# A change to a kernel

A Trainium2 kernel in Tile. Each change is traced through the code before it is run; then its result is given, and at the end why.

## The inputs

From the reference program:

~~~python
D_MODEL = 1024
BATCH = 1
SEQ = 512
DEPTH = 1
SSD_EXPAND = 2
D_INNER = SSD_EXPAND * D_MODEL
SSD_HEAD_DIM = 64
SSD_HEADS = D_INNER // SSD_HEAD_DIM
SSD_GROUPS = 8
D_STATE = 128
SSD_CONV = 4
SSD_CHUNK = 128
SSD_CONV_DIM = D_INNER + 2 * SSD_GROUPS * D_STATE
SSD_NORM_GROUP = D_INNER // SSD_GROUPS
ATTN_WINDOWS = (128, 512, 2048)
ATTN_DILATIONS = (1, 4, 16)
ATTN_N_GROUPS = 3
ATTN_HEADS_PER_GROUP = 8
ATTN_HEAD_DIM = 64
ATTN_BLOCK = 128
ATTN_WIDTH = ATTN_N_GROUPS * ATTN_HEADS_PER_GROUP * ATTN_HEAD_DIM
ATTN_OUT = ATTN_HEADS_PER_GROUP * ATTN_HEAD_DIM
D_FF = 2816
FFN_CONV = 3
EPS = 1e-6
IN_WIDTHS = (D_INNER, SSD_CONV_DIM, SSD_HEADS, ATTN_WIDTH, ATTN_WIDTH, ATTN_WIDTH, D_MODEL, D_MODEL)
IN_SPLITS = tuple(sum(IN_WIDTHS[:i + 1]) for i in range(len(IN_WIDTHS) - 1))
D_IN_PROJ = sum(IN_WIDTHS)
kernel_name = 'hybrid_ssd_dilated_attn_block'
_drawn_inputs = setup_inputs
def setup_inputs(seed: int = 0) -> dict:
    key = jax.random.key(seed)
    ks = jax.random.split(key, 20)
    f32 = jnp.float32
    def dense(k, shape, fan_in):
        return jax.random.normal(k, shape, f32) * fan_in ** -0.5
    def gain(k, shape):
        return 1.0 + 0.05 * jax.random.normal(k, shape, f32)
    x = jax.random.normal(ks[0], (BATCH, SEQ, D_MODEL), f32)
    norm1_g = gain(ks[1], (DEPTH, D_MODEL))
    w_in = dense(ks[2], (DEPTH, D_MODEL, D_IN_PROJ), D_MODEL)
    ssd_conv_w = dense(ks[3], (DEPTH, SSD_CONV, SSD_CONV_DIM), SSD_CONV)
    ssd_conv_b = 0.02 * jax.random.normal(ks[4], (DEPTH, SSD_CONV_DIM), f32)
    dt0 = jnp.exp(jax.random.uniform(ks[5], (DEPTH, SSD_HEADS), f32, math.log(1e-3), math.log(1e-1)))
    dt_bias = dt0 + jnp.log(-jnp.expm1(-dt0))
    a_log = jnp.log(jax.random.uniform(ks[6], (DEPTH, SSD_HEADS), f32, 1.0, 16.0))
    d_skip = 1.0 + 0.1 * jax.random.normal(ks[7], (DEPTH, SSD_HEADS), f32)
    ssd_norm_g = gain(ks[8], (DEPTH, D_INNER))
    w_ssd_proj = dense(ks[9], (DEPTH, D_INNER, D_MODEL), D_INNER)
    q_norm_g = gain(ks[10], (DEPTH, ATTN_HEAD_DIM))
    k_norm_g = gain(ks[11], (DEPTH, ATTN_HEAD_DIM))
    w_attn_proj = dense(ks[12], (DEPTH, ATTN_OUT, D_MODEL), ATTN_OUT)
    w_out = dense(ks[13], (DEPTH, D_MODEL, D_MODEL), D_MODEL)
    norm2_g = gain(ks[14], (DEPTH, D_MODEL))
    w_up = dense(ks[15], (DEPTH, D_MODEL, 2 * D_FF), D_MODEL)
    ffn_conv_w = dense(ks[16], (DEPTH, FFN_CONV, 2 * D_FF), FFN_CONV)
    ffn_conv_b = 0.02 * jax.random.normal(ks[17], (DEPTH, 2 * D_FF), f32)
    w_down = dense(ks[18], (DEPTH, D_FF, D_MODEL), D_FF)
    return {'x': x, 'norm1_g': norm1_g, 'w_in': w_in, 'ssd_conv_w': ssd_conv_w, 'ssd_conv_b': ssd_conv_b,
            'dt_bias': dt_bias, 'a_log': a_log, 'd_skip': d_skip, 'ssd_norm_g': ssd_norm_g,
            'w_ssd_proj': w_ssd_proj, 'q_norm_g': q_norm_g, 'k_norm_g': k_norm_g,
            'w_attn_proj': w_attn_proj, 'w_out': w_out, 'norm2_g': norm2_g, 'w_up': w_up,
            'ffn_conv_w': ffn_conv_w, 'ffn_conv_b': ffn_conv_b, 'w_down': w_down}
def setup_inputs(seed=0):
    import zlib
    import numpy as np
    out = dict(_drawn_inputs(seed))
    spreads = {}
    factors = {'ssd_conv_b': 3.782, 'q_norm_g': 8.0, 'k_norm_g': 8.0, 'ffn_conv_b': 4.343}
    for name, (base, spread) in spreads.items():
        noise = np.random.default_rng([zlib.crc32(name.encode()), seed]).standard_normal(out[name].shape)
        drawn = base * np.exp(spread * noise) if base else spread * noise
        out[name] = __import__('jax').numpy.asarray(drawn.astype(out[name].dtype))
    for name, factor in factors.items():
        out[name] = (out[name] * factor).astype(out[name].dtype)
    return out
~~~

## The kernel

This version passes the check below.

~~~python
from contextlib import ExitStack
import concourse.bass as bass
import concourse.tile as tile
from concourse import mybir
from concourse.masks import make_identity
from concourse._compat import with_exitstack
F32 = mybir.dt.float32
F32R = mybir.dt.float32r
AF = mybir.ActivationFunctionType
ALU = mybir.AluOpType
AX = mybir.AxisListType
PSUM = bass.MemoryType.PSUM
DRAM = bass.MemoryType.DRAM
P = 128
S = 512
NT = S // P
D = 1024
KD = D // P
EPS = 1e-6
NEG = -1.0e30
LAG = 2
ORDERED = lambda E: {E.PE, E.Activation, E.DVE}
Z0, XS0, B0, C0, DT0 = 0, 2048, 4096, 5120, 6144
Q0, K0, V0, GS0, GA0 = 6176, 7712, 9248, 10784, 11808
DFF = 2816
NF = DFF // P
@with_exitstack
def kernel_body(
    ctx: ExitStack,
    tc: tile.TileContext,
    x, norm1_g, w_in, ssd_conv_w, ssd_conv_b, dt_bias, a_log, d_skip, ssd_norm_g,
    w_ssd_proj, q_norm_g, k_norm_g, w_attn_proj, w_out, norm2_g, w_up,
    ffn_conv_w, ffn_conv_b, w_down, out,
):
    nc = tc.nc
    x, out = x[0], out[0]
    w_in, w_ssd_proj, w_attn_proj, w_out, w_up, w_down = (
        w[0] for w in (w_in, w_ssd_proj, w_attn_proj, w_out, w_up, w_down))
    def stt(o, a, s, b, op0, op1):
        nc.vector.scalar_tensor_tensor(o, a, s, b, op0=op0, op1=op1)
    def pool(name, side="left", bufs=1):
        return tc.tile_pool(name=name, bufs=bufs, side=side, reuse_waits="tile")
    cp = ctx.enter_context(pool("const"))
    wp = ctx.enter_context(pool("weights"))
    pp = ctx.enter_context(tc.tile_pool(name="psum", bufs=1, space=PSUM))
    dp = ctx.enter_context(tc.tile_pool(name="dram", bufs=1, space=DRAM))
    def bank(tag, name):
        return pp.tile([P, 512], F32, tag=tag, name=name, bufs={"mm": 4, "tr": 2, "aux": 2}[tag])
    def chan_piece(w, c0, n, k0=0, nk=KD):
        return w[k0 * P:(k0 + nk) * P, c0:c0 + n].rearrange("(k p) c -> p k c", p=P)
    pieces = []
    for g in range(3):
        for c0 in (V0, Q0, K0):
            pieces += [chan_piece(w_in, c0 + g * 512, 512, k, 2) for k in range(0, KD, 2)]
    for g in range(8):
        pieces += [chan_piece(w_in, c, P) for c in (
            B0 + g * P, C0 + g * P, XS0 + g * 256, XS0 + g * 256 + P, Z0 + g * 256, Z0 + g * 256 + P)]
    pieces += [chan_piece(w_in, c0 + m * P, P) for c0 in (GS0, GA0) for m in range(KD)]
    pieces += [chan_piece(w_attn_proj, m * 256, 256, 0, 4) for m in range(4)]
    pieces += [chan_piece(w_ssd_proj, m * 512, 512, k, 2) for m in range(2) for k in range(0, 16, 2)]
    pieces += [chan_piece(w_out, n * 512, 512, k, 2) for n in range(2) for k in range(0, KD, 2)]
    pieces += [chan_piece(w_up, i * DFF + m * P, P) for m in range(NF) for i in range(2)]
    pieces += [chan_piece(w_down, n * 512, 512, k, 2) for n in range(2) for k in range(0, NF, 2)]
    made = []
    used = [0]
    def make_piece():
        n = len(made)
        if n == len(pieces):
            return
        src = pieces[n]
        shape = [P, src.shape[1], src.shape[2]]
        raw = wp.tile(shape, F32, tag="raw", name=f"raw{n}", bufs=3)
        nc.sync.dma_start(raw, src)
        hi = wp.tile(shape, F32R, tag="whi", name=f"whi{n}", bufs=3)
        lo = wp.tile(shape, F32R, tag="wlo", name=f"wlo{n}", bufs=3)
        nc.scalar.copy(hi, raw)
        nc.vector.tensor_sub(lo, raw, hi.bitcast(F32))
        made.append((hi, lo))
    def next_piece(ahead=1):
        i = used[0]
        used[0] += 1
        while len(made) < min(i + 1 + ahead, len(pieces)):
            make_piece()
        return made[i]
    sides = []
    def tick():
        for s in list(sides):
            if s[1] > 0:
                s[1] -= 1
                continue
            try:
                s[1] = (next(s[0]) or 1) - 1
            except StopIteration:
                sides.remove(s)
    def start(gen, wait=0):
        sides.append([gen, wait])
    def finish():
        while sides:
            tick()
    def mm_chan(ps, w, xh, xl, c=0, n=P, nk=KD, t0=0, nt=S, ticks=True):
        hi, lo = w
        i, total = 0, 3 * nk
        for a, b in ((hi, xh), (hi, xl), (lo, xh)):
            for k in range(nk):
                nc.tensor.matmul(ps[:, t0:t0 + nt], a[:, k, c:c + n], b[:, k, t0:t0 + nt],
                                 start=(i == 0), stop=(i == total - 1))
                i += 1
                if ticks and i == 12 and total > 12:
                    tick()
    ET = mybir.EngineType
    ctx.enter_context(tc.manual_schedule(engines=ORDERED(ET)))
    ident = cp.tile([P, P], F32, tag="ident", name="ident")
    make_identity(nc, ident)
    ones = cp.tile([P, P], F32, tag="ones", name="ones")
    nc.vector.memset(ones, 1.0)
    nhalf = cp.tile([P, 1], F32, tag="nhalf", name="nhalf")
    nc.vector.memset(nhalf, -0.5)
    epsb = cp.tile([P, 1], F32, tag="epsb", name="epsb")
    nc.vector.memset(epsb, EPS)
    triu = cp.tile([P, P], F32, tag="triu", name="triu")
    nc.gpsimd.affine_select(out=triu, in_=ones, pattern=[[1, P]], compare_op=ALU.is_ge,
                            fill=0.0, base=0, channel_multiplier=-1)
    tril = cp.tile([P, P], F32, tag="tril", name="tril")
    nc.gpsimd.affine_select(out=tril, in_=ones, pattern=[[-1, P]], compare_op=ALU.is_ge,
                            fill=0.0, base=0, channel_multiplier=1)
    sc = cp.tile([P, 368], F32, tag="sc", name="sc")
    CW, CB, GS, FB, FW = 0, 128, 168, 192, 236
    qkg = cp.tile([P, 2], F32, tag="qkg", name="qkg")
    dsk = cp.tile([P, 16], F32, tag="dsk", name="dsk")
    acs = cp.tile([P, NT, 32], F32, tag="acs", name="acs")
    dtt = cp.tile([P, NT, 32], F32, tag="dtt", name="dtt")
    dtd = cp.tile([P, NT, 32], F32, tag="dtd", name="dtd")
    cdec = cp.tile([P, NT, 32], F32, tag="cdec", name="cdec")
    wdh = cp.tile([P, KD, 32], F32R, tag="wdh", name="wdh")
    wdl = cp.tile([P, KD, 32], F32R, tag="wdl", name="wdl")
    scr_a = dp.tile([32, S], F32, tag="scr_a", name="scr_a")
    scr_e = dp.tile([32, S], F32, tag="scr_e", name="scr_e")
    stat = dp.tile([S, 3, 16], F32, tag="stat", name="stat")
    scr_v = dp.tile([8, S], F32, tag="scr_v", name="scr_v")
    scr_r = dp.tile([8, S], F32, tag="scr_r", name="scr_r")
    scr_f = dp.tile([24, S], F32, tag="scr_f", name="scr_f")
    comb_cm = pool("comb")
    comb = comb_cm.__enter__()
    hT_cm = pool("hT")
    hT = hT_cm.__enter__()
    hh = hT.tile([P, KD, S], F32R, tag="hh", name="hh")
    hl = hT.tile([P, KD, S], F32R, tag="hl", name="hl")
    ap_cm = pool("attn_out", side="right")
    ap = ap_cm.__enter__()
    ah = ap.tile([P, 4, S], F32R, tag="ah", name="ah")
    al = ap.tile([P, 4, S], F32R, tag="al", name="al")
    yp_cm = pool("ssd_y", side="right")
    yp = yp_cm.__enter__()
    ysb = yp.tile([P, 16, S], F32, tag="ysb", name="ysb")
    def wide(b):
        return ysb[:, b:b + 2, :].rearrange("p a b -> p (a b)")
    def rstd(ss, rs, n):
        nc.vector.tensor_scalar(ss, ss, 1.0 / n, EPS, op0=ALU.mult, op1=ALU.add)
        nc.gpsimd.tensor_tensor(rs, ss, nhalf.broadcast_to(tuple(ss.shape)) if ss.shape[1] > 1 else nhalf, op=ALU.pow)
    def transpose_split(hn, t, name, oh, ol):
        for half in range(2):
            ps = bank("tr", f"tr_{name}{t}_{half}")
            for k in range(4):
                kk = half * 4 + k
                nc.tensor.transpose(ps[:, k * P:(k + 1) * P], hn[:, kk * P:(kk + 1) * P], ident)
            p3 = ps.rearrange("p (k t) -> p k t", k=4)
            o = (slice(None), slice(half * 4, half * 4 + 4), slice(t * P, (t + 1) * P))
            nc.scalar.copy(oh[o], p3)
            nc.vector.tensor_sub(ol[o], p3, oh[o].bitcast(F32))
    gbr = ysb[0:1, 14:16, :].rearrange("p a b -> p (a b)")
    nc.sync.dma_start(wide(0), x[0:P, :])
    nc.sync.dma_start(gbr, norm1_g)
    nc.sync.dma_start(wide(2), x[P:2 * P, :])
    make_piece()
    for t in range(2, NT):
        nc.sync.dma_start(wide(2 * t), x[t * P:(t + 1) * P, :])
    gb1 = []
    for i in range(2):
        ps = bank("aux", f"ps_gb{i}")
        nc.tensor.matmul(ps, ones[0:1, :], gbr[:, i * 512:(i + 1) * 512], start=True, stop=True)
        gb1.append(ps)
    for t in range(NT):
        xt, hn = wide(2 * t), wide(8 + 2 * (t % 2))
        ss = cp.tile([P, 1], F32, tag="ss", name=f"ss_{t}", bufs=4)
        rs = cp.tile([P, 1], F32, tag="rs", name=f"rs_{t}", bufs=4)
        nc.scalar.activation(wide(12), xt, AF.Square, accum_out=ss)
        rstd(ss, rs, D)
        for i in range(2):
            c = slice(i * 512, (i + 1) * 512)
            stt(hn[:, c], xt[:, c], rs, gb1[i], ALU.mult, ALU.mult)
        transpose_split(hn, t, "x", hh, hl)
    def params():
        r1, r2, r3, r4 = (ysb[:n, 12, i * P:(i + 1) * P] for i, n in enumerate((128, 108, 88, 44)))
        nc.sync.dma_start(r1, ssd_conv_w[0].rearrange("k (b p) -> (k b) p", p=P))
        o = 0
        for v, n in ((ssd_conv_b, 32), (norm1_g, 8), (ssd_norm_g, 16), (norm2_g, 8), (ffn_conv_b, 44)):
            nc.sync.dma_start(r2[o:o + n, :], v[0].rearrange("(b p) -> b p", p=P))
            o += n
        nc.sync.dma_start(r3, ffn_conv_w[0, 0:2].rearrange("k (b p) -> (k b) p", p=P))
        nc.sync.dma_start(r4, ffn_conv_w[0, 2].rearrange("(b p) -> b p", p=P))
        for j, v in enumerate((q_norm_g, k_norm_g)):
            for i in range(2):
                nc.sync.dma_start(qkg[i * 64:(i + 1) * 64, j:j + 1], v[0].unsqueeze(1))
        nc.vector.tensor_scalar(qkg[:, 0:1], qkg[:, 0:1], 0.125, None, op0=ALU.mult)
        for i in range(2):
            nc.sync.dma_start(dsk[i * 64:(i + 1) * 64, :],
                              d_skip[0].rearrange("(b i) -> i b", i=2)[i].partition_broadcast(64))
        yield 3
        ps = bank("tr", "ps_sc")
        o = 0
        for r, n in ((r1, 128), (r2, 108), (r3, 88), (r4, 44)):
            nc.tensor.transpose(ps[:, o:o + n], r, ident[:n, :n])
            o += n
        nc.vector.tensor_copy(sc, ps[:, :368])
    def time_steps():
        def small(i):
            return ysb[:, 13, i * P:(i + 1) * P] if i < 4 else ysb[:, 15, (i - 4) * P:(i - 3) * P]
        wdt = ysb[:, 14, 0:256].rearrange("p (k c) -> p k c", k=KD)
        nc.sync.dma_start(wdt, chan_piece(w_in, DT0, 32))
        dtb = cp.tile([32, 1], F32, tag="dtb", name="dtb")
        nc.sync.dma_start(dtb, dt_bias[0].unsqueeze(1))
        abc = cp.tile([P, 32], F32, tag="abc", name="abc")
        nc.sync.dma_start(abc, a_log[0].partition_broadcast(P))
        yield 2
        nc.scalar.copy(wdh, wdt)
        nc.vector.tensor_sub(wdl, wdt, wdh.bitcast(F32))
        nc.scalar.activation(abc, abc, AF.Exp)
        yield 1
        ps = bank("aux", "ps_dt")
        mm_chan(ps[:32, :], (wdh, wdl), hh, hl, n=32, ticks=False)
        dtr = ysb[0:32, 12, :]
        nc.scalar.activation(dtr, ps[:32, :], AF.Identity, bias=dtb, scale=1.0)
        yield 1
        ps = bank("aux", "ps_dtT")
        for c in range(NT):
            nc.tensor.transpose(ps[:, c * 32:(c + 1) * 32], dtr[:, c * P:(c + 1) * P], ident[:32, :32])
        v, e, r, s_, s2, h = (small(i) for i in range(6))
        nc.vector.tensor_copy(v, ps[:, :P])
        stt(e, v, -1.0, v, ALU.mult, ALU.max)
        nc.scalar.activation(e, e, AF.Exp, scale=-1.0)
        yield 1
        nc.vector.tensor_scalar(r, e, 2.0, None, op0=ALU.add)
        nc.vector.reciprocal(r, r)
        nc.vector.tensor_mul(s_, e, r)
        nc.vector.tensor_mul(s2, s_, s_)
        nc.vector.tensor_scalar(h, s2, 1.0 / 17, None, op0=ALU.mult)
        yield 1
        for d in (15, 13, 11, 9, 7, 5, 3):
            stt(h, h, 1.0 / d, s2, ALU.add, ALU.mult)
        stt(h, h, 1.0, s_, ALU.add, ALU.mult)
        yield 1
        nc.vector.tensor_scalar(v, v, 0.0, None, op0=ALU.max)
        dt2 = dtt.rearrange("p c h -> p (c h)")
        stt(dt2, h, 2.0, v, ALU.mult, ALU.add)
        av = small(6)
        stt(av.rearrange("p (c h) -> p c h", c=NT), dtt, -1.0, abc.unsqueeze(1).broadcast_to((P, NT, 32)),
            ALU.mult, ALU.mult)
        yield 1
        ps = bank("aux", "ps_acs")
        nc.tensor.matmul(ps[:, 0:P], triu, av, start=True, stop=True)
        nc.tensor.matmul(ps[:, P:2 * P], ones, av, start=True, stop=True)
        acs2 = acs.rearrange("p c h -> p (c h)")
        nc.vector.tensor_copy(acs2, ps[:, 0:P])
        nc.scalar.activation(cdec.rearrange("p c h -> p (c h)"), ps[:, P:2 * P], AF.Exp)
        dd, ea = small(1), small(2)
        nc.vector.tensor_sub(dd, ps[:, P:2 * P], acs2)
        nc.vector.tensor_scalar(dd, dd, 0.0, None, op0=ALU.min)
        nc.scalar.activation(dd, dd, AF.Exp)
        nc.vector.tensor_mul(dtd.rearrange("p c h -> p (c h)"), dt2, dd)
        nc.scalar.activation(ea, acs2, AF.Exp)
        yield 2
        ps = bank("aux", "ps_acsT")
        nc.tensor.transpose(ps[:, 0:P], acs2, ident)
        nc.tensor.transpose(ps[:, P:2 * P], ea, ident)
        at = ysb[:, 14, 256:512].rearrange("p (j l) -> p j l", j=2)
        nc.vector.tensor_copy(at, ps[:, :2 * P].rearrange("p (j l) -> p j l", j=2))
        for j, scr in enumerate((scr_a, scr_e)):
            for c in range(NT):
                nc.sync.dma_start(scr[:, c * P:(c + 1) * P], at[c * 32:(c + 1) * 32, j, :])
    start(params())
    start(time_steps(), 6)
    aa_cm = pool("attn_a", side="right")
    aa = aa_cm.__enter__()
    ab_cm = pool("attn_b", side="right")
    ab = ab_cm.__enter__()
    mneg = aa.tile([P, 3, P], F32, tag="mneg", name="mneg")
    for j, src in enumerate((triu, tril)):
        nc.vector.tensor_scalar(mneg[:, j, :], src, -NEG, NEG, op0=ALU.mult, op1=ALU.add)
    res4 = aa.tile([P, 4], F32, tag="res4", name="res4")
    nc.vector.reduce_sum(res4, ident.rearrange("p (a b) -> p b a", b=4), axis=AX.X)
    nc.vector.tensor_mul(mneg[:, 2, :].rearrange("p (a b) -> p a b", b=4),
                         tril.rearrange("p (a b) -> p a b", b=4),
                         res4.unsqueeze(1).broadcast_to((P, 32, 4)))
    nc.vector.tensor_scalar(mneg[:, 2, :], mneg[:, 2, :], -NEG, NEG, op0=ALU.mult, op1=ALU.add)
    kz = aa.tile([P, 4, 2, S], F32, tag="kz", name="kz")
    nc.gpsimd.memset(kz[64:128, :, 0, :], 0.0)
    nc.gpsimd.memset(kz[0:64, :, 1, :], 0.0)
    vts = [(aa, ab)[i].tile([P, NT, 512], F32, tag=f"vt{i}", name=f"vt{i}") for i in range(2)]
    qts = [(aa, ab)[i].tile([P, 4, S], F32, tag=f"qt{i}", name=f"qt{i}") for i in range(2)]
    sts = [comb.tile([P, NT, 2, 8], F32, tag=f"st{g}", name=f"st{g}") for g in range(3)]
    def tok(g, k, b, h):
        if g == 0:
            return h[:, k, b * P:(b + 1) * P]
        return h[:, k, :].rearrange("p (i q) -> p q i", q=4)[:, b, :]
    def proj_tok(g, name, fin):
        pss = [bank("mm", f"ps_{name}{b}") for b in range(NT)]
        for kq in range(4):
            hi, lo = next_piece()
            for b in range(NT):
                for j, (w, xx) in enumerate(((hi, hh), (hi, hl), (lo, hh))):
                    for k in range(2):
                        nc.tensor.matmul(pss[b], tok(g, kq * 2 + k, b, xx), w[:, k, :],
                                         start=(kq == 0 and j == 0 and k == 0),
                                         stop=(kq == 3 and j == 2 and k == 1))
                if kq == 3:
                    fin(b, pss[b])
                if b % 2:
                    tick()
    def norm_heads(which, g, b, ps):
        nm = f"{which}_{g}_{b}"
        qr = ab.tile([P, 512], F32, tag="qr", name=f"qr{nm}", bufs=4)
        nc.scalar.copy(qr, ps)
        sq = ab.tile([P, 512], F32, tag="qsq", name=f"qsq{nm}", bufs=1)
        nc.scalar.activation(sq, qr, AF.Square)
        ss = ab.tile([P, 8], F32, tag="qss", name=f"qss{nm}", bufs=4)
        nc.vector.reduce_sum(ss, sq.rearrange("p (h d) -> p h d", h=8), axis=AX.X)
        rs = ab.tile([P, 8], F32, tag="qrs", name=f"qrs{nm}", bufs=4)
        rstd(ss, rs, 64)
        def later():
            q3 = qr.rearrange("p (h d) -> p h d", h=8)
            nc.vector.tensor_mul(q3, q3, rs.unsqueeze(2).broadcast_to((P, 8, 64)))
            yield 1
            ps = bank("tr", f"ps_tq{nm}")
            for j in range(4):
                nc.tensor.transpose(ps[:, j * P:(j + 1) * P], qr[:, j * P:(j + 1) * P], ident)
            p3 = ps.rearrange("p (j t) -> p j t", j=4)
            bs = slice(b * P, (b + 1) * P)
            if which == 0:
                nc.scalar.activation(qts[g % 2][:, :, bs], p3, AF.Copy, scale=qkg[:, 0:1])
            else:
                nc.scalar.activation(kz[0:64, :, 0, bs], p3[0:64], AF.Copy, scale=qkg[0:64, 1:2])
                nc.vector.tensor_scalar(kz[64:128, :, 1, bs], p3[64:128], qkg[64:128, 1:2], None, op0=ALU.mult)
        start(later(), 1)
    pv = {}
    def chain(g, j, b, nb):
        nm = f"{g}_{j}_{b}"
        qt, vt, st = qts[g % 2], vts[g % 2], sts[g]
        nk = 2 if (g == 0 and b > 0) else 1
        n = nk * P
        k0 = (b - nk + 1) * P
        w = nb * 2 * n
        ps = bank("aux", f"ps_s{nm}")
        for i in range(nb):
            nc.tensor.matmul(ps[:, i * 2 * n:(i + 1) * 2 * n], qt[:, j, (b + i) * P:(b + i + 1) * P],
                             kz[:, j, :, k0 + i * P:k0 + i * P + n], start=True, stop=True)
        s = aa.tile([P, 512], F32, tag="s", name=f"s{nm}", bufs=3)
        s3 = s[:, :w].rearrange("p (r k) -> p r k", k=n)
        mk = mneg[:, 2] if g == 2 else mneg[:, 2 - nk:2].rearrange("p a k -> p (a k)")
        nc.vector.tensor_add(s3, ps[:, :w].rearrange("p (r k) -> p r k", k=n),
                             mk.unsqueeze(1).broadcast_to((P, 2 * nb, n)))
        top = aa.tile([P, 4], F32, tag="top", name=f"top{nm}", bufs=3)
        nc.vector.reduce_max(top[:, :2 * nb], s3, axis=AX.X)
        neg = aa.tile([P, 4], F32, tag="neg", name=f"neg{nm}", bufs=3)
        nc.vector.tensor_scalar(neg[:, :2 * nb], top[:, :2 * nb], -1.0, None, op0=ALU.mult)
        nc.vector.tensor_copy(st[:, b:b + nb, 0, 2 * j:2 * j + 2],
                              top[:, :2 * nb].rearrange("p (b h) -> p b h", h=2))
        for i in range(nb):
            for h in range(2):
                nc.scalar.activation(s3[:, 2 * i + h], s3[:, 2 * i + h], AF.Exp, bias=neg[:, 2 * i + h:2 * i + h + 1],
                                     accum_out=st[:, b + i, 1, 2 * j + h:2 * j + h + 1])
        yield LAG
        pst = bank("tr", f"ps_pt{nm}")
        for o in range(0, w, P):
            nc.tensor.transpose(pst[:, o:o + P], s[:, o:o + P], ident)
        pt = aa.tile([P, 512], F32, tag="pt", name=f"pt{nm}", bufs=2)
        if b % 2:
            nc.scalar.copy(pt[:, :w], pst[:, :w])
        else:
            nc.vector.tensor_copy(pt[:, :w], pst[:, :w])
        yield 1
        if b == 0:
            pv[g, j] = bank("aux", f"ps_pv{g}_{j}")
        pso = pv[g, j]
        for i in range(nb):
            for h in range(2):
                for kb in range(nk):
                    o = ((i * 2 + h) * nk + kb) * P
                    nc.tensor.matmul(pso[h * 64:(h + 1) * 64, (b + i) * P:(b + i + 1) * P],
                                     vt[:, b + i - nk + 1 + kb, (2 * j + h) * 64:(2 * j + h + 1) * 64],
                                     pt[:, o:o + P], start=(kb == 0), stop=(kb == nk - 1))
        if b + nb == NT:
            o = ysb[:, 4 + 4 * g + j, :]
            if g == 0:
                nc.vector.tensor_copy(o, pso)
            else:
                nc.vector.tensor_copy(o.rearrange("p (i q) -> p q i", q=4), pso.rearrange("p (q i) -> p q i", q=4))
            if j == 3:
                for c in range(NT):
                    dst = (stat[c * P:(c + 1) * P, g, :] if g == 0 else
                           stat.rearrange("(i q) g s -> q i g s", q=4)[c, :, g, :])
                    nc.sync.dma_start(dst, st[:, c].rearrange("p a h -> p (a h)"))
                if g == 2:
                    start(combine(), 1)
    def launch(g):
        nb = 1 if g == 0 else 2
        for j in range(4):
            for b in range(0, NT, nb):
                start(chain(g, j, b, nb))
                yield 1
    def combine():
        st = comb.tile([P, NT, 3, 2, 8], F32, tag="cst", name="cst")
        nc.sync.dma_start(st, stat.rearrange("(t p) g (a h) -> p t g a h", p=P, a=2))
        yield 2
        mx = comb.tile([P, NT, 8], F32, tag="mx", name="mx")
        nc.vector.tensor_max(mx, st[:, :, 0, 0, :], st[:, :, 1, 0, :])
        nc.vector.tensor_max(mx, mx, st[:, :, 2, 0, :])
        f = comb.tile([P, NT, 3, 8], F32, tag="f", name="f")
        for g in range(3):
            nc.vector.tensor_sub(f[:, :, g, :], st[:, :, g, 0, :], mx)
        nc.scalar.activation(f, f, AF.Exp)
        den = comb.tile([P, NT, 8], F32, tag="den", name="den")
        tmp = comb.tile([P, NT, 3, 8], F32, tag="tmp", name="tmp")
        for g in range(3):
            nc.vector.tensor_mul(tmp[:, :, g, :], f[:, :, g, :], st[:, :, g, 1, :])
        nc.vector.tensor_add(den, tmp[:, :, 0, :], tmp[:, :, 1, :])
        nc.vector.tensor_add(den, den, tmp[:, :, 2, :])
        nc.vector.reciprocal(den, den)
        for g in range(3):
            nc.vector.tensor_mul(f[:, :, g, :], f[:, :, g, :], den)
        yield 1
        ps = bank("tr", "ps_fT")
        for t in range(NT):
            nc.tensor.transpose(ps[:24, t * P:(t + 1) * P], f[:, t].rearrange("p g h -> p (g h)"), ident)
        ft = comb.tile([24, S], F32, tag="ft", name="ft")
        nc.vector.tensor_copy(ft, ps[:24, :])
        nc.sync.dma_start(scr_f, ft)
        yield 2
        fbs = {}
        def load(j, g):
            fbs[j, g] = comb.tile([P, S], F32, tag="fb", name=f"fb{j}_{g}", bufs=3)
            for i in range(2):
                r = g * 8 + 2 * j + i
                nc.sync.dma_start(fbs[j, g][i * 64:(i + 1) * 64, :], scr_f[r, :].partition_broadcast(64))
        for g in range(3):
            load(0, g)
        yield 2
        for j in range(4):
            acc = ysb[:, 4 + j, :]
            for g in range(3):
                num = ysb[:, 4 + 4 * g + j, :]
                nc.vector.tensor_mul(num, num, fbs[j, g])
                if g > 0:
                    nc.vector.tensor_add(acc, acc, num)
                if j < 3:
                    load(j + 1, g)
            nc.scalar.copy(ah[:, j, :], acc)
            yield 1
            nc.vector.tensor_sub(al[:, j, :], acc, ah[:, j, :].bitcast(F32))
            yield 1
    for g in range(3):
        proj_tok(g, f"v{g}_", lambda b, ps: nc.scalar.copy(vts[g % 2][:, b, :], ps))
        for which in (0, 1):
            proj_tok(g, f"qk{which}{g}_", lambda b, ps: norm_heads(which, g, b, ps))
        start(launch(g), 4)
    sa_cm = pool("ssd_a")
    late = {}
    def conv4(ps, blk, acc):
        nc.scalar.activation(acc, ps, AF.Identity, bias=sc[:, CB + blk:CB + blk + 1],
                             scale=sc[:, CW + 96 + blk:CW + 97 + blk])
        for sh in (1, 2, 3):
            i = CW + (3 - sh) * 32 + blk
            stt(acc[:, sh:], ps[:, :S - sh], sc[:, i:i + 1], acc[:, sh:], ALU.mult, ALU.add)
    decay = {}
    def load_decay(g):
        if g < 8:
            hs = slice(4 * g, 4 * g + 4)
            bc = late["b"].tile([P, 4, S], F32, tag="bc", name=f"bc_{g}", bufs=2)
            nc.sync.dma_start(bc, scr_a[hs, :].partition_broadcast(P))
            eb = late["b"].tile([P, 2, S], F32, tag="eb", name=f"eb_{g}", bufs=2)
            for i in range(2):
                nc.sync.dma_start(eb[i * 64:(i + 1) * 64],
                                  scr_e[hs, :].rearrange("(b i) l -> i b l", i=2)[i].partition_broadcast(64))
            decay[g] = bc, eb
    def ssd_side(g, bct, xst, zs, at):
        sp = late["b"]
        def T(tag, shape, bufs=1):
            return sp.tile(shape, F32, tag=tag, name=f"{tag}_{g}", bufs=bufs)
        hs = slice(4 * g, 4 * g + 4)
        mt, eb = decay[g]
        m4 = mt.rearrange("p h (c l) -> p h c l", c=NT)
        nc.vector.tensor_sub(m4, acs[:, :, hs].rearrange("p c h -> p h c").unsqueeze(3).broadcast_to((P, 4, NT, P)), m4)
        yield 1
        nc.scalar.activation(mt, mt, AF.Relu)
        nc.scalar.activation(mt, mt, AF.Exp, scale=-1.0)
        yield at["cb"]
        cbm = T("cbm", [P, NT, P])
        ps = bank("aux", f"ps_cb{g}")
        for c in range(NT):
            cs = slice(c * P, (c + 1) * P)
            nc.tensor.matmul(ps[:, cs], bct[:, 0, cs], bct[:, 1, cs], start=True, stop=True)
        nc.vector.tensor_mul(cbm, ps.rearrange("p (c l) -> p c l", c=NT),
                             triu.unsqueeze(1).broadcast_to((P, NT, P)))
        btok = T("btok", [P, 3, P])
        ps = bank("tr", f"ps_bt{g}")
        for c in range(3):
            nc.tensor.transpose(ps[:, c * P:(c + 1) * P], bct[:, 0, c * P:(c + 1) * P], ident)
        nc.scalar.copy(btok.rearrange("p c n -> p (c n)"), ps[:, :3 * P])
        yield 1
        nc.vector.tensor_mul(m4, m4, cbm.unsqueeze(1).broadcast_to((P, 4, NT, P)))
        yield at["x"]
        xdt = T("xdt", [P, NT, 4, 64])
        xdc = T("xdc", [P, 3, 4, 64])
        for hf in range(2):
            ps = bank("tr", f"ps_xt{g}_{hf}")
            for c in range(2):
                for j in range(2):
                    o = c * 256 + j * P
                    t0 = (2 * hf + c) * P
                    nc.tensor.transpose(ps[:, o:o + P], xst[:, j, t0:t0 + P], ident)
            p4 = ps.rearrange("p (c h d) -> p c h d", c=2, h=4)
            cc = slice(2 * hf, 2 * hf + 2)
            nc.vector.tensor_mul(xdt[:, cc], p4, dtt[:, cc, hs].unsqueeze(3).broadcast_to((P, 2, 4, 64)))
            n = 2 - hf
            cc = slice(2 * hf, 2 * hf + n)
            nc.vector.tensor_mul(xdc[:, cc], p4[:, :n], dtd[:, cc, hs].unsqueeze(3).broadcast_to((P, n, 4, 64)))
            yield 1
        prev = T("prev", [P, 3, 4, 64])
        for c in range(3):
            ps = bank("aux", f"ps_st{g}_{c}")
            nc.tensor.matmul(ps[:, :256], btok[:, c, :], xdc[:, c].rearrange("p h d -> p (h d)"),
                             start=True, stop=True)
            p3 = ps[:, :256].rearrange("p (h d) -> p h d", h=4)
            if c == 0:
                nc.vector.tensor_copy(prev[:, 0], p3)
            else:
                nc.vector.tensor_mul(prev[:, c], prev[:, c - 1],
                                     cdec[:, c, hs].unsqueeze(2).broadcast_to((P, 4, 64)))
                nc.vector.tensor_add(prev[:, c], prev[:, c], p3)
        yield at["y"]
        sq = T("sq", [P, 2, S])
        for j in range(2):
            b = 2 * g + j
            y = ysb[:, b, :]
            psy = bank("aux", f"ps_y{g}_{j}")
            for c in range(NT):
                cs = slice(c * P, (c + 1) * P)
                for i in range(2):
                    nc.tensor.matmul(psy[i * 64:(i + 1) * 64, cs], xdt[:, c, 2 * j + i, :],
                                     mt[:, 2 * j + i, cs], start=True, stop=True)
            pso = bank("aux", f"ps_o{g}_{j}")
            for c in range(1, NT):
                cs = slice(c * P, (c + 1) * P)
                nc.tensor.matmul(pso[:, cs], prev[:, c - 1, 2 * j:2 * j + 2, :].rearrange("p h d -> p (h d)"),
                                 bct[:, 1, cs], start=True, stop=True)
            stt(y, xst[:, j, :], dsk[:, b:b + 1], psy, ALU.mult, ALU.add)
            nc.vector.tensor_mul(sq[:, j, P:], pso[:, P:], eb[:, j, P:])
            nc.vector.tensor_add(y[:, P:], y[:, P:], sq[:, j, P:])
            nc.vector.tensor_mul(y, y, zs[:, j, :])
            nc.scalar.activation(sq[:, j, :], y, AF.Square)
            yield 2 - j
        load_decay(g + 2)
        nc.gpsimd.tensor_add(sq[:, 0, :], sq[:, 0, :], sq[:, 1, :])
        yield 2
        ps = bank("aux", f"ps_n{g}")
        nc.tensor.matmul(ps[0:1, :], ones[:, 0:1], sq[:, 0, :], start=True, stop=True)
        vv = T("vv", [1, S])
        nc.scalar.activation(vv, ps[0:1, :], AF.Identity, bias=epsb[0:1], scale=1.0 / 256)
        nc.sync.dma_start(scr_v[g], vv)
        yield 2
        rv = T("rv", [P, NT], 2)
        nc.sync.dma_start(rv, scr_v[g].rearrange("(p c) -> p c", c=NT))
        yield 2
        nc.gpsimd.tensor_tensor(rv, rv, nhalf.broadcast_to((P, NT)), op=ALU.pow)
        nc.sync.dma_start(scr_r[g].rearrange("(p c) -> p c", c=NT), rv)
    def silus(*tiles):
        for o in tiles:
            nc.scalar.activation(o, o, AF.Silu)
        yield 1
    normal = {"cb": 5, "x": 2, "y": 2}
    tiles = {}
    def branch_tiles(g):
        tiles[g] = [late["a"].tile([P, 2, S], F32, tag=t, name=f"{t}_{g}", bufs=2) for t in ("bct", "xst", "zs")]
    for g in range(8):
        if g > 0:
            branch_tiles(g)
        if g > 1:
            side = ssd_side(g, *tiles[g], normal if g > 2 else {"cb": 1, "x": 1, "y": 2})
            start(side, 0 if g > 2 else 6)
        banks = []
        for i in range(6):
            w = next_piece()
            banks.append(bank("mm", f"ps_ssd{g}_{i}"))
            mm_chan(banks[i], w, hh, hl)
            if (g, i) == (0, 1):
                ab_cm.__exit__(None, None, None)
                late["a"] = sa_cm.__enter__()
                branch_tiles(0)
            if (g, i) != (0, 0):
                bct, xst, zs = tiles[g]
                for k in ((0, 1) if (g, i) == (0, 1) else (i,)):
                    if k < 2:
                        conv4(banks[k], 16 + 8 * k + g, bct[:, k, :])
                    elif k < 4:
                        conv4(banks[k], 2 * g + k - 2, xst[:, k - 2, :])
                    else:
                        nc.scalar.copy(zs[:, k - 4, :], banks[k])
            if i % 2 and g > 0:
                start(silus(tiles[g][i // 2]), 1)
            tick()
            if (g, i) == (1, 1):
                assert not any(s[0].__name__ in ("chain", "launch") for s in sides)
                aa_cm.__exit__(None, None, None)
                sb_cm = pool("ssd_b", side="right")
                late["b"] = sb_cm.__enter__()
                load_decay(0)
                load_decay(1)
                start(ssd_side(0, *tiles[0], {"cb": 1, "x": 1, "y": 1}), 1)
                start(ssd_side(1, *tiles[1], {"cb": 5, "x": 2, "y": 1}), 2)
                start(silus(*tiles[0]), 1)
    def gate(m, o):
        w = next_piece()
        ps = bank("mm", f"ps_gate{m}")
        mm_chan(ps, w, hh, hl)
        nc.scalar.activation(o, ps, AF.Sigmoid)
        tick()
    early = [late["a"].tile([P, 2, S], F32, tag=t, name=f"{t}_gate", bufs=2) for t in ("bct", "xst", "zs")]
    for m in range(6):
        gate(m, early[m // 2][:, m % 2, :])
    finish()
    sb_cm.__exit__(None, None, None)
    gp_cm = pool("gates", side="right")
    gp = gp_cm.__enter__()
    gt = gp.tile([P, 16, S], F32, tag="gt", name="gt")
    for i in range(3):
        nc.gpsimd.tensor_copy(gt[:, 2 * i:2 * i + 2, :], early[i])
    sa_cm.__exit__(None, None, None)
    for m in range(6, 16):
        if m < 14:
            g = m - 6
            rr = gp.tile([P, S], F32, tag="rr", name=f"rr{g}", bufs=2)
            nc.sync.dma_start(rr, scr_r[g].partition_broadcast(P))
            for b in (2 * g, 2 * g + 1):
                stt(ysb[:, b, :], ysb[:, b, :], sc[:, GS + b:GS + b + 1], rr, ALU.mult, ALU.mult)
        gate(m, gt[:, m, :])
    for m2 in range(4):
        w = next_piece()
        for j in range(2):
            m = 2 * m2 + j
            ps = bank("mm", f"ps_ap{m}")
            mm_chan(ps, w, ah, al, c=j * P, nk=4)
            nc.vector.tensor_mul(gt[:, 8 + m, :], gt[:, 8 + m, :], ps)
    hT_cm.__exit__(None, None, None)
    comb_cm.__exit__(None, None, None)
    mp_cm = pool("merged")
    mp = mp_cm.__enter__()
    mh = mp.tile([P, KD, S], F32R, tag="mh", name="mh")
    ml = mp.tile([P, KD, S], F32R, tag="ml", name="ml")
    with pool("ysplit") as sp:
        splits = {}
        def split_y(n):
            if n not in splits and n < 16:
                splits[n] = []
                for k in range(2):
                    b = (n % 8) * 2 + k
                    yh = sp.tile([P, S], F32R, tag="yh", name=f"yh{n}_{k}", bufs=6)
                    yl = sp.tile([P, S], F32R, tag="yl", name=f"yl{n}_{k}", bufs=6)
                    nc.scalar.copy(yh, ysb[:, b, :])
                    nc.vector.tensor_sub(yl, ysb[:, b, :], yh.bitcast(F32))
                    splits[n].append((yh, yl))
            return splits.get(n)
        for m4 in range(2):
            pss = [bank("mm", f"ps_sp{m4}_{j}") for j in range(4)]
            for k2 in range(8):
                hi, lo = next_piece()
                ys = split_y(8 * m4 + k2)
                split_y(8 * m4 + k2 + 1)
                for j in range(4):
                    cs = slice(j * P, (j + 1) * P)
                    for i, (w, xi) in enumerate(((hi, 0), (hi, 1), (lo, 0))):
                        for k in range(2):
                            nc.tensor.matmul(pss[j], w[:, k, cs], ys[k][xi],
                                             start=(k2 == 0 and i == 0 and k == 0),
                                             stop=(k2 == 7 and i == 2 and k == 1))
            for j in range(4):
                m = m4 * 4 + j
                nc.vector.tensor_mul(gt[:, m, :], gt[:, m, :], pss[j])
                nc.vector.tensor_add(gt[:, m, :], gt[:, m, :], gt[:, 8 + m, :])
                nc.scalar.copy(mh[:, m, :], gt[:, m, :])
                nc.vector.tensor_sub(ml[:, m, :], gt[:, m, :], mh[:, m, :].bitcast(F32))
    gp_cm.__exit__(None, None, None)
    yp_cm.__exit__(None, None, None)
    ap_cm.__exit__(None, None, None)
    x1_cm = pool("x1", side="right")
    x1p = x1_cm.__enter__()
    x1 = x1p.tile([P, NT, D], F32, tag="x1", name="x1")
    h2h = x1p.tile([P, KD, S], F32R, tag="h2h", name="h2h")
    h2l = x1p.tile([P, KD, S], F32R, tag="h2l", name="h2l")
    nc.sync.dma_start(x1, x.rearrange("(t p) d -> p t d", p=P))
    def mm_tok(xh, xl, nk, name, fin, last):
        pss = [bank("mm", f"ps_{name}{b}") for b in range(NT)]
        def part(b, k0, w):
            for j, (ww, xx) in enumerate(((w[0], xh), (w[0], xl), (w[1], xh))):
                for k in range(2):
                    nc.tensor.matmul(pss[b], xx[:, k0 + k, b * P:(b + 1) * P], ww[:, k, :],
                                     start=(k0 == 0 and j == 0 and k == 0),
                                     stop=(k0 == nk - 2 and j == 2 and k == 1))
        for k0 in range(0, nk - 2 * last, 2):
            w = next_piece()
            for b in range(NT):
                part(b, k0, w)
        ws = [next_piece() for _ in range(last)]
        for b in range(NT):
            for i, w in enumerate(ws):
                part(b, nk - 2 * last + 2 * i, w)
            fin(b, pss[b])
            tick()
    np_cm = pool("norm2", side="right")
    n2 = np_cm.__enter__()
    gb2 = n2.tile([P, D], F32, tag="gb2", name="gb2")
    nc.sync.dma_start(gb2, norm2_g[0].partition_broadcast(P))
    sums = n2.tile([P, NT, 2], F32, tag="sums", name="sums")
    def add_x1(nh):
        def fin(b, ps):
            cs = slice(nh * 512, (nh + 1) * 512)
            xb = x1[:, b, :]
            nc.vector.tensor_add(xb[:, cs], xb[:, cs], ps)
            junk = n2.tile([P, 512], F32, tag="junk", name=f"junk{nh}_{b}", bufs=2)
            nc.scalar.activation(junk, xb[:, cs], AF.Square, accum_out=sums[:, b, nh:nh + 1])
            if nh == 0:
                return
            ss = n2.tile([P, 1], F32, tag="ss2", name=f"ss2_{b}", bufs=4)
            rs = n2.tile([P, 1], F32, tag="rs2", name=f"rs2_{b}", bufs=4)
            nc.vector.tensor_add(ss, sums[:, b, 0:1], sums[:, b, 1:2])
            rstd(ss, rs, D)
            hn = n2.tile([P, D], F32, tag="hn", name=f"hn{b}", bufs=2)
            for i in range(2):
                c = slice(i * 512, (i + 1) * 512)
                stt(hn[:, c], xb[:, c], rs, gb2[:, c], ALU.mult, ALU.mult)
            def later():
                yield 1
                transpose_split(hn, b, "h", h2h, h2l)
            start(later(), 1)
        return fin
    mm_tok(mh, ml, KD, "wo0_", add_x1(0), 1)
    mm_tok(mh, ml, KD, "wo1_", add_x1(1), 2)
    ff_cm = pool("ffn")
    act_cm = pool("act")
    def conv3(ps, blk, name):
        acc = late["f"].tile([P, S], F32, tag="facc", name=f"facc{name}", bufs=3)
        nc.scalar.activation(acc, ps, AF.Identity, bias=sc[:, FB + blk:FB + blk + 1],
                             scale=sc[:, FW + 88 + blk:FW + 89 + blk])
        for sh in (1, 2):
            i = FW + (2 - sh) * 44 + blk
            stt(acc[:, sh:], ps[:, :S - sh], sc[:, i:i + 1], acc[:, sh:], ALU.mult, ALU.add)
        return acc
    for m in range(NF):
        ws = [next_piece(), next_piece()] if m == 0 else None
        blocks = [bank("mm", f"ps_u{m}_{i}") for i in range(2)]
        if m == 0:
            for half in range(2):
                for i in range(2):
                    mm_chan(blocks[i], ws[i], h2h, h2l, t0=half * 256, nt=256, ticks=False)
                    if half == 0:
                        tick()
                        tick()
            assert not sides
            np_cm.__exit__(None, None, None)
            mp_cm.__exit__(None, None, None)
            late["f"] = ff_cm.__enter__()
            late["act"] = act_cm.__enter__()
            act_h = late["act"].tile([P, NF, S], F32R, tag="acth", name="acth")
            act_l = late["act"].tile([P, NF, S], F32R, tag="actl", name="actl")
        for i in range(2):
            if m > 0:
                mm_chan(blocks[i], next_piece(), h2h, h2l)
            acc = conv3(blocks[i], m + NF * i, f"{m}_{i}")
            if i == 0:
                nc.scalar.activation(acc, acc, AF.Silu)
                gate_acc = acc
            else:
                nc.vector.tensor_mul(acc, acc, gate_acc)
                nc.scalar.copy(act_h[:, m, :], acc)
                nc.vector.tensor_sub(act_l[:, m, :], acc, act_h[:, m, :].bitcast(F32))
    def store(nh):
        def fin(b, ps):
            cs = slice(nh * 512, (nh + 1) * 512)
            nc.vector.tensor_add(x1[:, b, cs], x1[:, b, cs], ps)
            nc.sync.dma_start(out[b * P:(b + 1) * P, cs], x1[:, b, cs])
        return fin
    for nh in range(2):
        mm_tok(act_h, act_l, NF, f"wd{nh}_", store(nh), 2)
    act_cm.__exit__(None, None, None)
    ff_cm.__exit__(None, None, None)
    x1_cm.__exit__(None, None, None)
_INS = ['x', 'norm1_g', 'w_in', 'ssd_conv_w', 'ssd_conv_b', 'dt_bias', 'a_log', 'd_skip', 'ssd_norm_g',
        'w_ssd_proj', 'q_norm_g', 'k_norm_g', 'w_attn_proj', 'w_out', 'norm2_g', 'w_up',
        'ffn_conv_w', 'ffn_conv_b', 'w_down']
_OUTS = [((1, 512, 1024), 'float32')]
def kernel(**inputs):
    import numpy as _np
    import concourse.bacc as _bacc
    import concourse.tile as _tile
    from concourse import mybir as _mybir
    from concourse.bass_utils import run_bass_kernel_spmd as _run
    nc = _bacc.Bacc("TRN2", target_bir_lowering=False, num_devices=1)
    arrays, args = {}, []
    for name in _INS:
        a = _np.ascontiguousarray(inputs[name])
        arrays[f"in_{name}_dram"] = a
        args.append(nc.dram_tensor(f"in_{name}_dram", a.shape, _mybir.dt.from_np(a.dtype), kind="ExternalInput").ap())
    for i, (shape, dtype) in enumerate(_OUTS):
        dt = _mybir.dt.from_np(_np.dtype(dtype))
        args.append(nc.dram_tensor(f"out_{i}_dram", shape, dt, kind="ExternalOutput").ap())
    with _tile.TileContext(nc) as tc:
        kernel_body(tc, *args)
    r = _run(nc, [arrays], core_ids=[0])
    return r.results[0]["out_0_dram"]
~~~

## The check

Each version is built for the chip and then run in the instruction-level simulator with its race detector on. The run must end, and the outputs must be finite and agree with the reference within bounds. A version can fail by a data race, a semaphore race, a deadlock, NaN or inf, wrong values, a read of memory that it has not written, or a refusal by the build. The simulator fills memory that was never written with NaN and refuses most reads of bytes that still belong to an earlier tile. Tile gives a tile its slot at its first write; tiles of one tag take their slots in the order in which the code first writes them, while other ready work may be reordered; a deadlock over slots is found when the kernel is built.

## Change 1, to the kernel above

~~~diff
--- before.py
+++ after.py
@@ -76,7 +76,7 @@
         nc.scalar.copy(hi, raw)
         nc.vector.tensor_sub(lo, raw, hi.bitcast(F32))
         made.append((hi, lo))
-    def next_piece(ahead=1):
+    def next_piece(ahead=2):
         i = used[0]
         used[0] += 1
         while len(made) < min(i + 1 + ahead, len(pieces)):
@@ -179,7 +179,7 @@
         ps = bank("aux", f"ps_gb{i}")
         nc.tensor.matmul(ps, ones[0:1, :], gbr[:, i * 512:(i + 1) * 512], start=True, stop=True)
         gb1.append(ps)
-    for t in range(NT):
+    def first_norm(t):
         xt, hn = wide(2 * t), wide(8 + 2 * (t % 2))
         ss = cp.tile([P, 1], F32, tag="ss", name=f"ss_{t}", bufs=4)
         rs = cp.tile([P, 1], F32, tag="rs", name=f"rs_{t}", bufs=4)
@@ -188,7 +188,8 @@
         for i in range(2):
             c = slice(i * 512, (i + 1) * 512)
             stt(hn[:, c], xt[:, c], rs, gb1[i], ALU.mult, ALU.mult)
-        transpose_split(hn, t, "x", hh, hl)
+    def first_tokens(t):
+        transpose_split(wide(8 + 2 * (t % 2)), t, "x", hh, hl)
     def params():
         r1, r2, r3, r4 = (ysb[:n, 12, i * P:(i + 1) * P] for i, n in enumerate((128, 108, 88, 44)))
         nc.sync.dma_start(r1, ssd_conv_w[0].rearrange("k (b p) -> (k b) p", p=P))
@@ -302,11 +303,13 @@
         if g == 0:
             return h[:, k, b * P:(b + 1) * P]
         return h[:, k, :].rearrange("p (i q) -> p q i", q=4)[:, b, :]
-    def proj_tok(g, name, fin):
+    def proj_tok(g, name, fin, before=None):
         pss = [bank("mm", f"ps_{name}{b}") for b in range(NT)]
         for kq in range(4):
             hi, lo = next_piece()
             for b in range(NT):
+                if g == 0 and kq == 0 and before:
+                    before(b)
                 for j, (w, xx) in enumerate(((hi, hh), (hi, hl), (lo, hh))):
                     for k in range(2):
                         nc.tensor.matmul(pss[b], tok(g, kq * 2 + k, b, xx), w[:, k, :],
@@ -457,8 +460,15 @@
             yield 1
             nc.vector.tensor_sub(al[:, j, :], acc, ah[:, j, :].bitcast(F32))
             yield 1
+    def before_v(b):
+        if b == 0:
+            first_norm(0)
+            first_norm(1)
+        first_tokens(b)
+        if b + 2 < NT:
+            first_norm(b + 2)
     for g in range(3):
-        proj_tok(g, f"v{g}_", lambda b, ps: nc.scalar.copy(vts[g % 2][:, b, :], ps))
+        proj_tok(g, f"v{g}_", lambda b, ps: nc.scalar.copy(vts[g % 2][:, b, :], ps), before_v)
         for which in (0, 1):
             proj_tok(g, f"qk{which}{g}_", lambda b, ps: norm_heads(which, g, b, ps))
         start(launch(g), 4)
@@ -708,7 +718,7 @@
             w = next_piece()
             for b in range(NT):
                 part(b, k0, w)
-        ws = [next_piece() for _ in range(last)]
+        ws = [next_piece(2 - i) for i in range(last)]
         for b in range(NT):
             for i, w in enumerate(ws):
                 part(b, nk - 2 * last + 2 * i, w)
@@ -754,7 +764,7 @@
             stt(acc[:, sh:], ps[:, :S - sh], sc[:, i:i + 1], acc[:, sh:], ALU.mult, ALU.add)
         return acc
     for m in range(NF):
-        ws = [next_piece(), next_piece()] if m == 0 else None
+        ws = [next_piece(2), next_piece(1)] if m == 0 else None
         blocks = [bank("mm", f"ps_u{m}_{i}") for i in range(2)]
         if m == 0:
             for half in range(2):
~~~

### Trace

1. The diff, hunk by hunk.
- `next_piece(ahead=2)`: the default look-ahead grows from 1 to 2; tags `raw`, `whi`, `wlo`, each `bufs=3`.
- The input norm loop becomes `first_norm(t)`: `ss`, `rs`, `wide(12)`, the hn areas `wide(8)`/`wide(10)`, PSUM `gb1` (tag `aux`).
- `first_tokens(t)` holds `transpose_split`: tag `tr`, `hh`, `hl`.
- `proj_tok` gains `before`, called at `g == 0 and kq == 0` for each b.
- `before_v(b)` drives the moved work and is passed only by the V projection.
- `mm_tok`: `ws = [next_piece(2 - i) for i in range(last)]`.
- The m == 0 step of the up projection: `[next_piece(2), next_piece(1)]`.

2. Weight slots in single-use loops. `while len(made) < min(i + 1 + ahead, len(pieces))` with ahead 2 makes pieces up to i+2. With three slots, piece i+2 takes the slot of piece i-1. Is any read of piece i-1 written after that point? In `proj_tok`, the SSD loop, `gate`, the `w_attn_proj` loop and the `m4`/`k2` loop, every matmul with w is written before the next `next_piece()`. First trip: `make_piece()` made piece 0; the call for i=0 makes 1 and 2, filling slots 1 and 2 with no reuse. i=1 makes 3 into slot 0, and piece 0's 24 matmuls are already written. A middle trip, i=40, makes 42 into the slot of 39, already used. At the end, `min(..., len(pieces))` stops the making, and `made[i]` exists. Side generators never call `next_piece`, so a `tick()` cannot shift this count.

3. Sites holding two pieces. In `mm_tok` with `last=2`, let the first be i. `next_piece(2)` makes i+2 into the slot of i-1, whose `part` calls precede it. `next_piece(1)` for i+1 requires only i+2, which is made. Pieces i, i+1, i+2 fill exactly three slots. Would the default have been used here, i+3 would claim slot i before its matmuls; the explicit 1 avoids that. With `last=1` only `next_piece(2)` runs. The following call for i+2 makes i+3 and i+4 over i and i+1, both consumed by the `for b` loop by then.

4. At m == 0 the pair k, k+1 is taken by `next_piece(2), next_piece(1)`, so k+2 is the farthest made. All `mm_chan` calls on `ws` come before m=1, whose call for k+2 makes k+3 and k+4 over k and k+1. For m>0 each `next_piece()` is consumed inside its own `mm_chan`. This closes the same way.

5. Deadlock through the ordered engines. PE, ScalarE and VectorE keep written order. The ScalarE copy of hi(i+2) now waits for PE to finish piece i-1. Does PE then need something later on ScalarE? The matmuls of i-1 need hi/lo(i-1), written earlier, and a `mm` bank. In the SSD loop, bank n needs the evacuation of bank n-4; even with block 0's conv delayed to (0,1), at most two banks wait unevacuated. In `proj_tok` the four `fin` calls are written before the next group's first matmul. Each wait therefore points to an instruction written earlier, so no cycle forms. `raw` slots follow too: raw(i+2) waits on the copy and subtract of i-1, both written before.

6. The moved norm, by hand. The call order at g=0, kq=0 is: b=0: norm 0, norm 1, tokens 0, norm 2, matmuls b=0. b=1: tokens 1, norm 3, matmuls, `tick()`. b=2: tokens 2, matmuls. b=3: tokens 3, matmuls, `tick()`. hn for norm 0 and 2 is `wide(8)`, for 1 and 3 `wide(10)`. Does norm 2 overwrite hn 0 before its transposes? Tokens 0 is written first, so Tile records a write after read. Norm 3 over hn 1 likewise follows tokens 1. The tokens for 2 and 3 read the second fills, which no intervening norm replaces.

7. Does the b=0 matmul read unwritten `hh`? `tok(0, k, b, xx)` reads columns b*128 to b*128+127 for a given k, and `transpose_split` for t=b writes both halves, k 0..7, at those columns. Tokens b precedes matmuls b. kq 1..3 and the g=1, 2 strided reads of all 512 columns come after tokens 3. The first `time_steps` read of `hh` (wait 6, then two yields) is past these too.

8. Sharing of `ysb` with the sides. `params` was started before this point and writes block 12 (r1..r4); `time_steps` uses 12 to 15. `first_norm` writes Square into blocks 12 and 13. Could a tick run `params` before the last Square? The first tick in `proj_tok` is after b=1, and norm 3 is written at b=1 before its matmuls. All four Squares thus precede the loads into block 12, and nothing is clobbered before use, since the Square output is discarded. Blocks 8 to 11 are next written by the group outputs `4 + 4 * g + j`, first at block 8 with g=1, far after tokens 3. x in blocks 0..7 is last read by norm 3.

9. PSUM. `gb1` holds both `aux` banks until norm 3. The next `aux` tile is `ps_dt`, after many ticks, so its first write follows norm 3. `tr` has two banks; eight token halves rotate with evacuations written directly after each. The open accumulation groups sit in the `mm` banks while transposes write `tr` banks; the Trainium skill, page "PSUM — Partial Sum Buffer", says a `first_mm` clears bits only in the bank containing its output, so the partial sums of `pss[0]` survive the interleaved transposes.

10. Names and operands. `ss` and `rs` keep four tiles in `bufs=4`. The instructions are the same ones with the same operands; only their place changed. `mneg` and `kz` set-up now precede the norms on VectorE and GpSimd and depend only on `ident`, `triu`, `tril`. `first_tokens` rebuilds the hn view with the same expression. The number of ticks is unchanged, so the assertions on `sides` see the same states. No tile grows.

11. Weighing. The riskiest new access is the write of piece i+2 into the slot of i-1, particularly at the two-piece sites; `next_piece(2 - i)` and `[next_piece(2), next_piece(1)]` keep it to three live pieces. The next is norm 3's Square against the loads of `params`, closed by `if b + 2 < NT` finishing at b=1 before the first tick. No fault remains; a pass is forecast.

Verdict before the run: it passes the check (chance of passing: 92 in 100).

### Result

The version passed the check.

## Why change 1 passed

A near version deadlocked:

~~~text
DeadlockException: Deadlock detected!
Tile whi129_6772 (needed by I-6774, InstTensorCopy from kernel.py::76) is waiting for a slot of tag 'whi' of pool 'weights' (bufs=3); all of that tag's slots are held by whi126_6706, whi127_6736, whi128_6766.
Tile raw132_7058 (needed by I-7059, InstDMACopy from kernel.py::73) is waiting for a slot of tag 'raw' of pool 'weights' (bufs=3); all of that tag's slots are held by raw129_6770, raw130_6896, raw131_6902.
If the tiles on a line above must be live at the same time, raise bufs= for their tag or give some of them another tag.
  line 824, in kernel: with _tile.TileContext(nc) as tc:
~~~

From that version to this one:

~~~diff
--- before.py
+++ after.py
@@ -719,5 +719,5 @@
             for b in range(NT):
                 part(b, k0, w)
-        ws = [next_piece() for _ in range(last)]
+        ws = [next_piece(2 - i) for i in range(last)]
         for b in range(NT):
             for i, w in enumerate(ws):
@@ -765,5 +765,5 @@
         return acc
     for m in range(NF):
-        ws = [next_piece(), next_piece()] if m == 0 else None
+        ws = [next_piece(2), next_piece(1)] if m == 0 else None
         blocks = [bank("mm", f"ps_u{m}_{i}") for i in range(2)]
         if m == 0:
~~~

The easiest place to break is the two-piece site in `mm_tok`, because `ahead=2` fills all three slots of `whi`, `wlo` and `raw`.

Counting `pieces` gives 128 before `w_up`, so the `wo1_` call takes 124 to 127 and holds 126 and 127 in `ws`. With plain `next_piece()` the second call makes 129 while 126 is unread. That is the near version's message: `whi129` waits while 126, 127 and 128 hold the slots.

The code shows the likely rest of the cycle. In ScalarE order the copy into `whi129` stands before the Squares of `fin`. Piece 126 is released only after the `part` of b=3, and PE meets the transposes of `later()` before that. Those need `hn`, which needs the Squares. The `raw132` line follows, since `raw129` cannot be released before that copy.

`next_piece(2 - i)` makes the second call ask only for 128, already made. `[next_piece(2), next_piece(1)]` likewise stops at 130, so 128 keeps its slot until its matmuls are written. Without it the same kind of cycle is likely there, but the message does not name that site (not run).

The rule comes from the code and the message: with `bufs=3` and ordered engines, a piece must not claim a slot whose last read is written later behind work needing that claim.

On a chip. No chip run of this version is shown, and a pass in the simulator leaves that open.

The trace in hindsight. Steps 3 and 4 decided it: "i+3 would claim slot i before its matmuls" is what the message shows with i = 126, and the explicit counts keep three pieces live. Recounted: 24 matmuls per piece in `proj_tok`, 42 over 39, and 128 to 130 at m == 0 all hold. Step 5 argues that every wait points to earlier written work, which the pass supports. Step 3 does not spell out why the late claim would close a cycle, through the transposes written between the `part` calls. No step rests on left-out lines.

To carry over. When a look-ahead is raised against a fixed `bufs`, check each site that takes several pieces before using any: the farthest piece made there must not need the slot of a piece whose reads are written later, behind work on an ordered engine that waits on that claim.
